# A change to a kernel

A Trainium2 kernel in Tile. Each change is traced through the code before it is run; then its result is given, and at the end why.

## The inputs

From the reference program:

~~~python
D_MODEL = 2048
BATCH = 1
SEQ = 512
DEPTH = 1
N_META = 16
D_MIX = D_MODEL
ATTN_WIDTH = D_MIX // 2
MLSTM_WIDTH = D_MIX - ATTN_WIDTH
ATTN_HEAD_DIM = 64
ATTN_HEADS = ATTN_WIDTH // (2 * ATTN_HEAD_DIM)
ATTN_V_DIM = 2 * ATTN_HEAD_DIM
ROPE_THETA = 10000.0
Q_BLOCK = 128
PAD_LEN = Q_BLOCK - N_META
MLSTM_HEADS = 4
MLSTM_V_DIM = MLSTM_WIDTH // MLSTM_HEADS
MLSTM_QK_DIM = MLSTM_V_DIM // 2
MLSTM_CHUNK = 64
CONV_WIDTH = 4
FORGET_BIAS_INIT = 3.0
PEER_HEADS = 8
PEER_N_KEYS = 128
PEER_N_EXPERTS = PEER_N_KEYS * PEER_N_KEYS
PEER_SUB_DIM = 128
PEER_KEY_DIM = 2 * PEER_SUB_DIM
PEER_TOPK = 16
PEER_TOK_BLOCK = 128
EPS = 1e-6
NEG = -1e30
IN_SIZES = (
    ATTN_HEADS * 2 * ATTN_HEAD_DIM,
    ATTN_HEADS * 2 * ATTN_HEAD_DIM,
    ATTN_HEADS * ATTN_V_DIM,
    MLSTM_HEADS * MLSTM_QK_DIM,
    MLSTM_HEADS * MLSTM_QK_DIM,
    MLSTM_HEADS * MLSTM_V_DIM,
    MLSTM_HEADS * MLSTM_V_DIM,
    MLSTM_HEADS,
    MLSTM_HEADS,
)
IN_COLS = sum(IN_SIZES)
def setup_inputs(seed: int = 0) -> dict:
    key = jax.random.key(seed)
    ks = jax.random.split(key, 18)
    f32 = jnp.float32
    nrm = lambda k, shape, scale: scale * jax.random.normal(k, shape, f32)
    return {
        'x': nrm(ks[0], (BATCH, SEQ, D_MODEL), 1.0),
        'meta_tokens': nrm(ks[1], (N_META, D_MODEL), 1.0),
        'norm_mix_w': 1.0 + nrm(ks[2], (DEPTH, D_MODEL), 0.02),
        'w_in': nrm(ks[3], (DEPTH, D_MODEL, IN_COLS), D_MODEL ** -0.5),
        'attn_lambda_qk': nrm(ks[4], (DEPTH, 4, ATTN_HEAD_DIM), 0.1),
        'attn_subln_w': 1.0 + nrm(ks[5], (DEPTH, ATTN_V_DIM), 0.02),
        'mlstm_conv_w': nrm(ks[6], (DEPTH, CONV_WIDTH, 2 * MLSTM_HEADS * MLSTM_QK_DIM), CONV_WIDTH ** -0.5),
        'mlstm_conv_b': nrm(ks[7], (DEPTH, 2 * MLSTM_HEADS * MLSTM_QK_DIM), 0.02),
        'mlstm_i_b': nrm(ks[8], (DEPTH, MLSTM_HEADS), 0.1),
        'mlstm_f_b': FORGET_BIAS_INIT + nrm(ks[9], (DEPTH, MLSTM_HEADS), 0.5),
        'mlstm_norm_w': 1.0 + nrm(ks[10], (DEPTH, MLSTM_WIDTH), 0.02),
        'w_out': nrm(ks[11], (DEPTH, D_MIX, D_MODEL), D_MIX ** -0.5),
        'norm_ffn_w': 1.0 + nrm(ks[12], (DEPTH, D_MODEL), 0.02),
        'peer_w_q': nrm(ks[13], (DEPTH, D_MODEL, PEER_HEADS * PEER_KEY_DIM), D_MODEL ** -0.5),
        'peer_sub_keys': nrm(ks[14], (DEPTH, PEER_HEADS, 2, PEER_N_KEYS, PEER_SUB_DIM), PEER_SUB_DIM ** -0.5),
        'peer_u': nrm(ks[15], (DEPTH, PEER_N_EXPERTS, D_MODEL), D_MODEL ** -0.5),
        'peer_v': nrm(ks[16], (DEPTH, PEER_N_EXPERTS, D_MODEL), D_MODEL ** -0.5),
        'norm_final_w': 1.0 + nrm(ks[17], (D_MODEL,), 0.02),
    }
def setup_inputs(seed=0):
    import zlib
    import numpy as np
    out = dict(_drawn_inputs(seed))
    spreads = {}
    factors = {'norm_mix_w': 2.743,
     'attn_lambda_qk': 8.0,
     'attn_subln_w': 5.126,
     'mlstm_conv_b': 8.0,
     'mlstm_i_b': 64.0,
     'mlstm_norm_w': 8.0,
     'norm_ffn_w': 8.0,
     'peer_w_q': 6.42,
     'peer_sub_keys': 6.43,
     'peer_u': 7.066,
     'peer_v': 6.408,
     'norm_final_w': 8.004}
    for name, (base, spread) in spreads.items():
        noise = np.random.default_rng([zlib.crc32(name.encode()), seed]).standard_normal(out[name].shape)
        drawn = base * np.exp(spread * noise) if base else spread * noise
        out[name] = __import__('jax').numpy.asarray(drawn.astype(out[name].dtype))
    for name, factor in factors.items():
        out[name] = (out[name] * factor).astype(out[name].dtype)
    return out
~~~

## The kernel

This version passes the check below. Parts that the changes do not touch are left out, as marked.

~~~python
import math
from contextlib import ExitStack
import numpy as np
import concourse.bass as bass
from concourse import mybir
F = mybir.dt.float32
R = mybir.dt.float32r
BF = mybir.dt.bfloat16
U32 = mybir.dt.uint32
I32 = mybir.dt.int32
AF = mybir.ActivationFunctionType
OP = mybir.AluOpType
AX = mybir.AxisListType
PSUM = bass.MemoryType.PSUM
DRAM = bass.MemoryType.DRAM
D = 2048
KD = 16
S = 512
NM = 16
T = S + NM
TB = 4
NH = 8
MH = 4
PH = 8
TOPK = 16
NK = 128
EPS = 1e-6
LAMBDA_INIT = 0.8 - 0.6 * math.exp(0.0)
# ... lines 29 to 45 stand in the diff
    a = [list(p) for p in ap.ap]
    return bass.AP(tensor=ap.tensor, offset=ap.offset, ap=a[:1] + [[0, n]] + a[1:])
def body(tc, I, out):
    nc = tc.nc
    top = ExitStack()
    with top:
        top.enter_context(tc.manual_schedule(engines={mybir.EngineType.PE}))
        cp = top.enter_context(tc.tile_pool(name="cp", bufs=1))
# ... lines 54 to 60 stand in the diff
            raw = raw or load_half(src, name)
            hi = wp.tile([128, 8, 128], R, name="hi" + name, tag="whi")
            lo = wp.tile([128, 8, 128], R, name="lo" + name, tag="wlo")
            nc.scalar.copy(hi, raw)
            eng.tensor_tensor(lo, raw, hi.bitcast(F), op=OP.subtract)
            return hi, lo
        def split_tile(src, name):
            return [split_half(src[b], f"{name}_{b}") for b in range(2)]
        def mm3(ps, w, k, xh, xl, cs):
            hi, lo = w[k // 8]
            a, b = hi[:, k % 8, :], lo[:, k % 8, :]
            nc.tensor.matmul(ps, a, xh[k][:, cs], start=(k == 0), stop=False)
            nc.tensor.matmul(ps, b, xh[k][:, cs], start=False, stop=False)
            nc.tensor.matmul(ps, a, xl[k][:, cs], start=False, stop=(k == KD - 1))
        def rsqrt_small(dst, src, scale, shape):
            nc.vector.tensor_scalar(dst, src, scale, EPS, op0=OP.mult, op1=OP.add)
            nc.gpsimd.tensor_tensor(dst, dst, neghalf[:shape[0], :shape[1]], op=OP.pow)
        def big(kind, k, n):
            return bp.tile([128, T], R, name=f"{kind}{k}", tag=f"b{n}")[:, :S if kind[0] != "x" else T]
        ident = cp.tile([128, 128], F, name="ident")
        nc.scalar.dma_start(ident, I["c_ident"])
        nmw = cp.tile([128, KD], F, name="nmw")
        nc.scalar.dma_start(nmw, I["nmw"])
        nfw = cp.tile([128, KD], F, name="nfw")
        neghalf = cp.tile([128, 16], F, name="neghalf")
# ... lines 86 to 93 stand in the diff
        pmm = sP.enter_context(tc.tile_pool(name="pmm", bufs=2, space=PSUM))
        sT = ExitStack()
        psx = sT.enter_context(tc.tile_pool(name="psx", bufs=6, space=PSUM))
        sC = ExitStack()
        mc = sC.enter_context(tc.tile_pool(name="mc", bufs=1))
        gi = mc.tile([MH, T], F, name="gi")
        gx = mc.tile([MH, T], F, name="gx")
        xh = [big("xh", k, k) for k in range(KD)]
        xl = [big("xl", k, KD + k) for k in range(KD)]
        halves = ((0, 272), (272, 256))
        wz = I["wz"]
# ... lines 105 to 109 left out
        xs = sX.enter_context(tc.tile_pool(name="xs", bufs=1, side="right"))
        sX.enter_context(tc.manual_schedule(engines={mybir.EngineType.Activation, mybir.EngineType.DVE,
                                                     mybir.EngineType.Pool}))
# ... lines 113 to 119 left out
        def sq(eng, nm, c):
            p = xt[nm].shape[0]
            x = xt[nm][:, 1024 * c:1024 * c + 1024]
            jk = xs.tile([p, 1024], BF, name="sq", tag="sq", bufs=4)
            acc = st[nm][:, c:c + 1]
# ... lines 125 to 132 left out
        def scale(eng, nm, c):
# ... lines 134 to 138 left out
        def evac(k, pk, hf):
            c0, n = halves[hf]
# ... lines 141 to 143 left out
        def gate_mm(ps, hf, k):
            c0, n = halves[hf]
            mm3(ps[:, :n], w[0], k, xh, xl, slice(c0, c0 + n))
        def gate_evac(ps, hf):
            c0, n = halves[hf]
# ... lines 149 to 184 left out
        gp = [pmm.tile([128, 512], F, name="psg0", tag="mm") for _ in range(2)]
# ... lines 186 to 223 left out
        L = locals()
        sX.close()
        sT.close()
        psc = sP.enter_context(tc.tile_pool(name="psc", bufs=2, space=PSUM))
        pms = sP.enter_context(tc.tile_pool(name="pms", bufs=2, space=PSUM))
        L["psc"], L["pms"] = psc, pms
        sM = ExitStack()
# ... lines 231 to 238 left out
def mixer(tc, I, L):
    nc = tc.nc
    (wsplit, mm3, rsqrt_small, xh, xl, mixT, ident, mc, pmm, psc, pms, gi, gx, halves, w) = (
        L[n] for n in ("wsplit", "mm3", "rsqrt_small", "xh", "xl", "mixT", "ident", "mc", "pmm", "psc", "pms",
                       "gi", "gx", "halves", "w"))
    with tc.tile_pool(name="wk", bufs=1, reuse_waits="tile") as wk:
# ... lines 245 to 257 left out
        for dst, src, n in ((mka, I["c_mka"], 128), (mkm, I["c_mkm"], S)):
# ... lines 259 to 271 left out
        nc.vector.tensor_reduce(ls, lt, axis=AX.X, op=OP.add)
# ... lines 273 to 282 left out
            t = wk.tile([MH, T], F, name="gt", tag="a")
# ... lines 284 to 408 left out
                po = pms.tile([128, 128], F, name="po", tag="ms")
# ... lines 410 to 413 left out
                jk = wk.tile([128, 256], BF, name="jk", tag="jk")
# ... lines 415 to 449 left out
        def mlstm(h, st):
# ... lines 451 to 456 left out
            for j in (4, 0, 1, 2, 3):
# ... lines 458 to 463 left out
                else:
                    nc.scalar.activation(wt[:, t0:t0 + 128], mb[:, 1, t0:t0 + 128], AF.Exp, bias=ub[:, j, h:h + 1],
                                         scale=-1.0)
                    if j < 3:
                        nc.scalar.activation(wt[:, t0 + 128:], mb[:, 0, t0 + 128:], AF.Exp, bias=ub[:, j, h:h + 1],
                                             scale=-1.0)
# ... lines 470 to 478 left out
            for i in range(TB):
# ... lines 480 to 486 left out
                jk = wk.tile([128, 256], BF, name="jk", tag="jk")
# ... lines 488 to 499 left out
            for e in range(2):
                pt = pms.tile([128, S], F, name="pth", tag="ms")
# ... lines 502 to 507 left out
        side = []
# ... lines 509 to 527 left out
        def half_evac(kind, h, part, st, ps, c0, n, last):
# ... lines 529 to 549 left out
            elif kind == "m":
# ... lines 551 to 561 left out
                else:
# ... lines 563 to 566 left out
                    if last:
                        def vn(e=part - 2, vT=st["v"]):
# ... lines 569 to 584 left out
        idx = 0
        side.append(gates())
        for kind, h in SEQ:
            st = {}
            for part in range({"g": 1, "a": 3, "m": 4, "o": 2}[kind]):
# ... lines 590 to 592 left out
                for hf, (c0, n) in enumerate(hv if kind != "g" else ()):
                    ps = pmm.tile([128, 512], F, name="ps", tag="mm")
                    for k in range(KD):
                        mm3(ps[:, :n], w[idx], k, xh, xl, slice(c0, c0 + n))
                        if (k % 3 < 2) if kind == "o" and h > 2 else k % (4 if n < 512 else 2) == (3 if n < 512 else 1):
                            advance()
                    half_evac(kind, h, part, st, ps, c0, n, hf == len(hv) - 1)
                w.pop(idx)
                idx += 1
        while active or side:
            advance()
SEQ = [("g", 0), ("a", 0), ("m", 0), ("a", 1), ("o", 0), ("a", 2), ("m", 1), ("a", 3), ("o", 1), ("a", 4), ("m", 2),
       ("a", 5), ("m", 3), ("a", 6), ("a", 7), ("o", 2), ("o", 3)]
# ... lines 606 to 612 stand in the diff
    x1p = sR.enter_context(tc.tile_pool(name="x1p", bufs=1, side="right"))
    x1 = x1p.tile([128, TB, D], F, name="x1")
    x1d = dp.tile([128, TB, D], F, name="x1d")
    ssp = x1p.tile([128, TB, 4], F, name="ssp")
    rs = x1p.tile([128, TB], F, name="rs")
    sQ = ExitStack()
    pmu = sQ.enter_context(tc.tile_pool(name="pmu", bufs=2, space=PSUM))
    h2h, h2l = [None] * KD, [None] * KD
    w = {}
    def qsplit(i):
        w[i] = split_tile(I["wq"][i], f"q{i}")
    with tc.tile_pool(name="op", bufs=1) as op_, tc.tile_pool(name="pso", bufs=6, space=PSUM) as pso:
        mh, ml, stores = {}, {}, []
        x1n = mixT.rearrange("p k s -> p (k s)").rearrange("p (b d) -> p b d", b=TB)
# ... lines 627 to 632 left out
        def transposes(k, hf):
# ... lines 634 to 636 left out
            cs = slice(256 * hf, 256 * hf + 256)
# ... lines 638 to 653 left out
        for i, (p, pr) in enumerate(seq):
            dc, tbs = passes[p]
# ... lines 656 to 659 left out
                ps = {tb: pso.tile([128, 512], F, name="po", tag="po") for tb in tbs}
# ... lines 661 to 666 left out
            hi, lo = (t.rearrange("p a b -> p (a b)") for t in ws.pop(i))
            for j in range(2):
                n = 2 * pr + j
                h, l = hi[:, 512 * j:512 * j + 512], lo[:, 512 * j:512 * j + 512]
                for tb in tbs:
                    sl = slice(128 * tb, 128 * tb + 128)
# ... lines 673 to 681 left out
            if pr == 7:
                for tb in tbs:
                    xo = x1[:, tb, 512 * dc:512 * dc + 512]
                    nc.vector.tensor_tensor(xo, xr[:, tb, :], ps[tb], op=OP.add)
                    jk = op_.tile([128, 512], F, name="jk2", tag="jk2")
                    nc.scalar.activation(jk, xo, AF.Square, accum_out=ssp[:, tb, dc:dc + 1])
                if dc == 3:
# ... lines 689 to 692 left out
                    for c in range(2):
                        for b in tbs:
                            sl = slice(1024 * c, 1024 * c + 1024)
# ... lines 696 to 699 left out
        def qunits(n):
            for _ in range(n):
                i, hf, k = units.pop(0)
                mm3(pq[i][:, 256 * hf:256 * hf + 256], w[i], k, h2h, h2l, slice(256 * hf, 256 * hf + 256))
        units = [(i, hf, k) for i, hf in ((0, 0), (1, 0), (0, 1), (1, 1)) for k in range(KD)]
        pq = [pmu.tile([128, 512], F, name="pu", tag="pu") for _ in range(2)]
        transposes(14, 0)
        transposes(15, 0)
        qsplit(1)
        for b in stores:
            nc.sync.dma_start(x1d[:, b, :], x1[:, b, :])
        qunits(QPRE)
        for k in range(KD):
# ... lines 713 to 733 stand in the diff
    up = sU.enter_context(tc.tile_pool(name="up", bufs=1))
    iota = up.tile([128, 128], F, name="iota")
    nc.scalar.dma_start(iota, I["c_iota"])
    iota4 = up.tile([128, 128, 4], BF, name="iota4")
# ... lines 738 to 765 stand in the diff
        ps = pmu.tile([128, 512], F, name="pu", tag="pu")
        nn = S if n < 16 else ND
        for k in range(KD):
            mm3(ps[:, :nn], w[n], k, h2h, h2l, slice(0, nn))
            if k == 7 and mid:
                mid()
        w.pop(n)
        return ps
    def u_chunk(c, mid=None):
        ps = step(16 + c, mid)
        at = h2p.tile([128, ND], F, name="at", tag="at", bufs=3)
        nc.scalar.activation(at, ps[:, :ND], AF.Gelu)
        nc.scalar.dma_start(Ad[c // 4, :, c % 4, :], at)
    with tc.tile_pool(name="tk", bufs=1) as tk, \
            tc.tile_pool(name="pss", bufs=2, space=PSUM) as pss, \
            tc.tile_pool(name="ptr", bufs=3, space=PSUM) as ptr:
        ids = tk.tile([128, TB, 128], F, name="ids")
        gs = tk.tile([128, 3, 128], F, name="gs")
# ... lines 784 to 786 left out
        def topk16(jobs):
            rest_ = [tk.tile([128, 128], F, name="mr", tag="mr", bufs=3)[:, :s.shape[1]] for _, _, s in jobs]
# ... lines 789 to 794 left out
            for (v, i, s), t in zip(jobs, rest_):
                nc.vector.max(v[:, 8:16], t)
            for (v, i, s), t in zip(jobs, rest_):
                nc.vector.max_index(i[:, 8:16], v[:, 8:16], t)
        def scores(h, p, qt):
            sk = tk.tile([128, 128], F, name="sk", tag="sk", bufs=2)
            nc.scalar.dma_start(sk, I["sk"][:, 2 * h + p, :])
            ps = pss.tile([128, TB, 128], F, name="pscore", tag="ps")
            for b in range(TB):
                nc.tensor.matmul(ps[:, b, :], qt[:, 128 * b:128 * b + 128], sk, start=True, stop=True)
            sc = tk.tile([128, TB, 128], F, name="scr", tag="scr", bufs=9)
            nc.scalar.copy(sc, ps)
            hd[h, p] = sc
            if p == 1:
                first.append(head_tasks(h, 3))
                for b in range(3):
                    bg.append(head_tasks(h, b))
        def head_tasks(h, b):
            st = {}
            cs = slice(16 * h, 16 * h + 16)
            def grid(dst, lo, hi):
                o = 0
                for i in range(5):
                    n = 16 // (i + 1)
                    nc.gpsimd.tensor_tensor(dst[:, o:o + n], lo[:, :n], bcast(hi[:, i], n), op=OP.add)
                    o += n
                nc.gpsimd.tensor_tensor(dst[:, o:o + 6].rearrange("p (a c) -> p a c", c=2), bcast_mid(lo[:, :2], 3),
                                        bcast(hi[:, 5:8], 2), op=OP.add)
                nc.gpsimd.tensor_tensor(dst[:, o + 6:o + 14], hi[:, 8:16], bcast(lo[:, 0], 8), op=OP.add)
            bv = (gsel if b == 3 else gs[:, b])[:, cs]
            def t1():
                sv = tk.tile([128, 2, 16], F, name="sv", tag="sv", bufs=3)
                si = tk.tile([128, 2, 16], U32, name="si", tag="si", bufs=3)
                st["sv"], st["si"] = sv, si
                return [(sv[:, p, :], si[:, p, :], hd[h, p][:, b, :]) for p in range(2)]
            def t1b():
                sv, si = st["sv"], st["si"]
                cd = tk.tile([128, 2, NCAND], F, name="cd", tag="cd", bufs=4)
                sif = tk.tile([128, 2, 16], F, name="sif", tag="sif", bufs=3)
                nc.scalar.activation(sif[:, 0, :], si[:, 0, :], AF.Copy, scale=128.0)
                nc.scalar.copy(sif[:, 1, :], si[:, 1, :])
                grid(cd[:, 0, :], sv[:, 1, :], sv[:, 0, :])
                grid(cd[:, 1, :], sif[:, 1, :], sif[:, 0, :])
                st["cd"] = cd
            def t2():
                st["bp"] = tk.tile([128, 16], U32, name="bp", tag="bp", bufs=3)
                return [(bv, st["bp"], st["cd"][:, 0, :])]
            def t2b():
                bpb = tk.tile([128, 16], BF, name="bpb", tag="bpb", bufs=3)
                nc.vector.tensor_copy(bpb, st["bp"])
                eq = tk.tile([128, NCAND, 16], BF, name="eqb", tag="eqb", bufs=2)
                nc.vector.tensor_tensor(eq, iom, bcast_mid(bpb, NCAND), op=OP.is_equal)
                oh = tk.tile([128, NCAND, 16], F, name="oh", tag="oh", bufs=2)
                nc.gpsimd.tensor_tensor(oh, eq, bcast(st["cd"][:, 1, :], 16), op=OP.mult)
                st["oh"] = oh
            def t3():
                oh = st["oh"]
                nc.vector.tensor_reduce(ids[:, b, cs], oh.rearrange("p c k -> p k c"), axis=AX.X, op=OP.add)
                if b == 3:
                    nc.vector.tensor_copy(idx[:, cs], ids[:, 3, cs])
                    routed.append(h)
            return t1, t1b, t2, t2b, t3
        def qcopy(ps):
            qt = tk.tile([128, S], F, name="qt", tag="qt", bufs=2)
            nc.scalar.copy(qt, ps)
            return qt
        pend = [(0, qcopy(pq[0])), (1, qcopy(pq[1]))]
        def mid():
            while pend:
                n, qt = pend.pop(0)
                scores(n // 2, n % 2, qt)
        pipe = [None, None]
        def bgstep():
            q = first or bg
            cur = q.pop(0) if q else None
            a, b = pipe
            if b:
                b[4]()
            topk16((cur[0]() if cur else []) + (a[2]() if a else []))
            if cur:
                cur[1]()
            if a:
                a[3]()
            pipe[:] = [cur, pipe[0]]
        man = ExitStack()
        man.enter_context(tc.manual_schedule(engines={mybir.EngineType.DVE}))
# ... lines 881 to 897 stand in the diff
        for g in (gsel, gs[:, 0], gs[:, 1], gs[:, 2]):
            g3 = g.rearrange("p (h k) -> p h k", h=PH)
            mx = tk.tile([128, PH], F, name="gmx", tag="gmx", bufs=2)
            nc.vector.tensor_copy(mx, g3[:, :, 0])
            nc.vector.tensor_tensor(g3, g3, bcast(mx, TOPK), op=OP.subtract)
            nc.scalar.activation(g, g, AF.Exp)
            nc.vector.tensor_reduce(mx, g3, axis=AX.X, op=OP.add)
            nc.vector.reciprocal(mx, mx)
            nc.vector.tensor_tensor(g3, g3, bcast(mx, TOPK), op=OP.mult)
        iu = tk.tile([128, 3, 128], U32, name="iu", tag="scr", bufs=9)
# ... lines 908 to 933 stand in the diff
                        rest_ = r
    with tc.tile_pool(name="gk", bufs=1, reuse_waits="tile") as gk, \
            tc.tile_pool(name="psg", bufs=2, space=PSUM) as psg, \
            tc.manual_schedule(engines={mybir.EngineType.Pool}):
        stg = {}
# ... lines 939 to 953 stand in the diff
                stg[tg] = gk.tile([128, NK, TG], F, name="stg", tag="stg")
            e1, eg = ge.pop(q)
# ... lines 956 to 1154 stand in the diff
def layout(inp):
    c = np.ascontiguousarray
    f = np.float32
    d = {}
    d["x"] = c(inp["x"].reshape(S, D))
    d["meta"] = c(inp["meta_tokens"])
    w = inp["w_in"][0]
    def halved(a):
        return c(a.reshape(-1, 128, 2, D // 2).transpose(0, 2, 1, 3))
    def wtile(cols):
        return w[:, cols].reshape(KD, 128, len(cols)).transpose(1, 0, 2).reshape(128, KD * len(cols))
# ... lines 1166 to 1168 left out
    tiles = [g.reshape(KD, 128, 128).transpose(1, 0, 2).reshape(128, D)]
    r = np.arange(128)
    for kind, h in SEQ[1:]:
# ... lines 1172 to 1224 left out
~~~

## The check

Each version is built for the chip and then run in the instruction-level simulator with its race detector on. The run must end, and the outputs must be finite and agree with the reference within bounds. A version can fail by a data race, a semaphore race, a deadlock, NaN or inf, wrong values, a read of memory that it has not written, or a refusal by the build. The simulator fills memory that was never written with NaN and refuses most reads of bytes that still belong to an earlier tile. Tile gives a tile its slot at its first write; tiles of one tag take their slots in the order in which the code first writes them, while other ready work may be reordered; a deadlock over slots is found when the kernel is built.

## Change 1, to the kernel above

~~~diff
--- before.py
+++ after.py
@@ -29,17 +29,20 @@
 TG = 32
 NCAND = 50
 NWARM = 20
-GC = 8
-UTAIL = 4
-DTAIL = 4
-VG0 = 8
-VG1 = 22
+UTAIL = 6
 VLA = 2
 VLL = 6
-PLA = 4
 GLAG = 8
 QPRE = 24
-ND = 384
+NB = 32
+NQ = 128 // NB
+SB = 128 // NQ
+ND = S - 128 - NB
+GROUPS = [8] + [16] * 7 + [8]
+NJ = 2 * (128 + SB)
+JU = 150
+AR = 20
+AR1 = 8
 def bcast(ap, n):
     return bass.AP(tensor=ap.tensor, offset=ap.offset, ap=[list(a) for a in ap.ap] + [[0, n]])
 def bcast_mid(ap, n):
@@ -54,7 +57,7 @@
         wp = top.enter_context(tc.tile_pool(name="wp", bufs=5))
         dp = top.enter_context(tc.tile_pool(name="dp", bufs=1, space=DRAM))
         def load_half(src, name, rawp=None):
-            raw = (rawp or wp).tile([128, 8, 128], F, name="raw" + name, tag="raw", bufs=5 if rawp else 3)
+            raw = (rawp or wp).tile([128, 8, 128], F, name="raw" + name, tag="raw", bufs=3)
             nc.sync.dma_start(raw, src.rearrange("p (k c) -> p k c", k=8))
             return raw
         def split_half(src, name, raw=None, eng=nc.vector):
@@ -86,8 +89,6 @@
         nc.gpsimd.memset(neghalf, -0.5)
         nc.scalar.activation(neghalf[:, 0:1], neghalf[:, 0:1], AF.Square, scale=1.0)
         nc.gpsimd.memset(neghalf[:, 0:1], -0.5)
-        wsel = cp.tile([128, 128], F, name="wsel")
-        ids2 = cp.tile([128, 128], I32, name="ids2")
         sB = ExitStack()
         bp = sB.enter_context(tc.tile_pool(name="bp", bufs=1))
         sP = ExitStack()
@@ -606,7 +607,6 @@
 def rest(tc, I, out, L):
     nc = tc.nc
     wp, dp, mixT, ident, nfw = L["wp"], L["dp"], L["mixT"], L["ident"], L["nfw"]
-    wsel, ids2 = L["wsel"], L["ids2"]
     split_half, load_half, split_tile, mm3, rsqrt_small, big = (
         L[n] for n in ("split_half", "load_half", "split_tile", "mm3", "rsqrt_small", "big"))
     sR = ExitStack()
@@ -713,21 +713,33 @@
             transposes(k, 1)
             qunits(1)
         qunits(len(units))
+    hB = dp.tile([NB, D], F, name="hB")
+    hn = []
+    for b in range(2):
+        cs = slice(1024 * b, 1024 * b + 1024)
+        t = wp.tile([128, 8, 128], F, name="nfr", tag="raw", bufs=3).rearrange("p a b -> p (a b)")
+        src = I["nfr"][0:1, cs]
+        nc.sync.dma_start(t, bass.AP(tensor=src.tensor, offset=src.offset, ap=[[0, 128], [1, 1024]]))
+        t2 = wp.tile([128, 8, 128], F, name="hB", tag="raw", bufs=3).rearrange("p a b -> p (a b)")
+        nc.vector.tensor_tensor(t2[128 - NB:], x1n[128 - NB:, 2, cs], t[128 - NB:], op=OP.mult)
+        nc.scalar.dma_start(hB[:, cs], t2[128 - NB:])
+        nc.vector.tensor_tensor(t, x1n[:, 3, cs], t, op=OP.mult)
+        hn.append(t)
+    sR.close()
+    L["sM"].close()
+    sG = ExitStack()
+    gr = sG.enter_context(tc.tile_pool(name="gr", bufs=1, side="right"))
+    gsel = gr.tile([128, 128], F, name="gsel")
+    idx = gr.tile([128, 128], I32, name="idx")
+    act = gr.tile([128, 128], F, name="act")
+    wB = gr.tile([128, SB], F, name="wB")
+    idxB = gr.tile([128, SB], I32, name="idxB")
+    actB = gr.tile([128, SB], F, name="actB")
+    h2n = gr.tile([128, D], F, name="h2n", tag="h2n")
+    for b in range(2):
+        nc.scalar.copy(h2n[:, 1024 * b:1024 * b + 1024], hn[b])
     sD = ExitStack()
     h2p = sD.enter_context(tc.tile_pool(name="h2p", bufs=1))
-    h2n = h2p.tile([128, D], F, name="h2n")
-    for b in range(2):
-        t = wp.tile([128, 8, 128], F, name="nfr", tag="raw", bufs=3)
-        src = I["nfr"][0:1, 1024 * b:1024 * b + 1024]
-        nc.sync.dma_start(t.rearrange("p a b -> p (a b)"),
-                          bass.AP(tensor=src.tensor, offset=src.offset, ap=[[0, 128], [1, 1024]]))
-        nc.vector.tensor_tensor(h2n[:, 1024 * b:1024 * b + 1024], x1n[:, 3, 1024 * b:1024 * b + 1024],
-                                t.rearrange("p a b -> p (a b)"), op=OP.mult)
-    sR.close()
-    L["sM"].close()
-    gsel = h2p.tile([128, 128], F, name="gsel")
-    idx = h2p.tile([128, 128], I32, name="idx")
-    act = h2p.tile([128, 128], F, name="act")
     Gd = dp.tile([ND // TG, 128, NK + 4, TG], F, name="Gd")
     Ad = dp.tile([NK // 4, 128, 4, ND], F, name="Ad")
     sU = ExitStack()
@@ -738,28 +750,50 @@
     nc.vector.tensor_copy(iota4, bcast(iota, 4))
     n1T = up.tile([128, ND], BF, name="n1T")
     n2T = up.tile([128, ND], BF, name="n2T")
-    gp = up.tile([128, 3, ND], F, name="gp")
+    gp = up.tile([128, 3, ND], BF, name="gp")
+    g0 = up.tile([128, ND], F, name="g0")
     bg, first, routed = [], [], []
-    ugs = {}
-    def dgather(k):
-        ug = ugs[k] = up.tile([128, D], F, name="ug", tag="ug", bufs=3)
-        nc.gpsimd.indirect_dma_start(out=ug, out_offset=None, in_=I["un"],
-                                     in_offset=bass.IndirectOffsetOnAxis(ap=idx[:, k:k + 1], axis=0))
-    def dmul(k):
-        ug = ugs.pop(k)
-        nc.vector.scalar_tensor_tensor(ug, ug, 1.0, h2n, op0=OP.mult, op1=OP.mult, accum_out=act[:, k:k + 1])
+    jobs = [("d", k) for k in range(128)] + [("D", k) for k in range(SB)]
+    jobs += [("A", k) for k in range(SB)] + [("a", k) for k in range(128)]
+    rows, nj, acc, own = {}, [0, 0], {"d": h2n}, {"d": act, "D": actB, "a": act, "A": wB}
+    def gather(j):
+        kind, k = jobs[j]
+        t = rows[j] = gr.tile([128, D], F, name="ug", tag="ug", bufs=3)
+        ix = idx if kind in "da" else idxB
+        nc.gpsimd.indirect_dma_start(out=t, out_offset=None, in_=I["un" if kind in "dD" else "vn"],
+                                     in_offset=bass.IndirectOffsetOnAxis(ap=ix[:, k:k + 1], axis=0))
+    def work(j):
+        kind, k = jobs[j]
+        t = rows.pop(j)
+        o = own[kind][:, k:k + 1]
+        if kind in "dD":
+            nc.vector.scalar_tensor_tensor(t, t, 1.0, acc[kind], op0=OP.mult, op1=OP.mult, accum_out=o)
+            if j in (127, 127 + SB):
+                nc.scalar.activation(own[kind], own[kind], AF.Gelu)
+            return
+        if k == 0:
+            if kind == "A":
+                acc["A"] = gr2[0].tile([128, D], F, name="yB", tag="h2nB")
+                nc.vector.tensor_tensor(wB, wB, actB, op=OP.mult)
+                nc.vector.tensor_tensor(act, act, gsel, op=OP.mult)
+            else:
+                acc["a"] = gr.tile([128, D], F, name="y3", tag="h2n")
+            nc.vector.tensor_scalar(acc[kind], t, o, None, op0=OP.mult)
+        else:
+            nc.vector.scalar_tensor_tensor(acc[kind], t, o, acc[kind], op0=OP.mult, op1=OP.add)
+    def run(n, ready=NJ):
+        while nj[1] < min(n, ready):
+            while nj[0] < min(ready, nj[1] + 3):
+                gather(nj[0])
+                nj[0] += 1
+            work(nj[1])
+            nj[1] += 1
+        while nj[0] < min(ready, nj[1] + 3):
+            gather(nj[0])
+            nj[0] += 1
+    gr2 = []
     sp = [I["wq"][i] for i in range(16)] + [I["u"][c] for c in range(NK)]
     w[2] = split_tile(sp[2], "d2")
-    nd = [0, 0]
-    def dfetch():
-        while nd[0] < 128 and nd[0] - nd[1] < 3:
-            dgather(nd[0])
-            nd[0] += 1
-    def dots(n):
-        while nd[1] < min(n, 128):
-            dfetch()
-            dmul(nd[1])
-            nd[1] += 1
     def step(n, mid=None):
         if n + 1 < len(sp):
             w[n + 1] = split_tile(sp[n + 1], f"d{n + 1}")
@@ -881,17 +915,12 @@
         for n in range(2, 16):
             ps = step(n, mid)
             pend.append((n, qcopy(ps)))
-            for _ in range(1 + n % 2):
-                bgstep()
+            bgstep()
         ci = 0
         while bg or first or pend or any(pipe):
             u_chunk(ci, mid)
-            if len(routed) < PH:
-                bgstep()
-                if len(routed) == PH:
-                    dfetch()
-            elif ci % 2:
-                dots(nd[1] + 2)
+            if ci % 2 and len(routed) > 1:
+                run(nj[1] + 1, 16 * len(routed) - 16 if len(routed) < PH else 128)
             else:
                 bgstep()
             ci += 1
@@ -908,26 +937,30 @@
         n1s = tk.tile([128, 3, 128], F, name="n1s", tag="scr", bufs=9)
         n2s = tk.tile([128, 3, 128], F, name="n2s", tag="scr", bufs=9)
         nc.vector.tensor_copy(iu, ids[:, 0:3, :])
+        for q in range(NQ):
+            ps_, cs = slice(NB * q, NB * q + NB), slice(SB * q, SB * q + SB)
+            nc.vector.tensor_copy(idxB[ps_], ids[128 - NB:, 2, cs])
+            nc.vector.tensor_copy(wB[ps_], gs[128 - NB:, 2, cs])
         ju = tk.tile([128, 3, 128], U32, name="ju", tag="scr", bufs=9)
         nc.vector.tensor_scalar(ju, iu, 7, None, op0=OP.logical_shift_right)
         nc.vector.tensor_copy(n1s, ju)
         nc.vector.tensor_scalar(iu, iu, 127, None, op0=OP.bitwise_and)
         nc.vector.tensor_copy(n2s, iu)
-        man.close()
         u_chunk(ci)
         ci += 1
         for src, dst in ((n1s, n1T), (n2s, n2T), (gs, None)):
             pt = ptr.tile([128, ND], F, name="ptt", tag="ptt")
             for b in range(3):
-                nc.tensor.transpose(pt[:, 128 * b:128 * b + 128], src[:, b, :], ident)
+                n = min(128, ND - 128 * b)
+                nc.tensor.transpose(pt[:, 128 * b:128 * b + n], src[:n, b, :], ident[:n, :n])
             if dst is not None:
                 nc.scalar.copy(dst, pt)
             else:
                 rest_ = pt
                 for i in range(3):
-                    gb = tk.tile([128, ND], BF, name="gb", tag="scr", bufs=9)
-                    nc.scalar.copy(gb, rest_)
-                    nc.scalar.copy(gp[:, i, :], gb)
+                    nc.scalar.copy(gp[:, i, :], rest_)
+                    if i == 0:
+                        nc.scalar.copy(g0, gp[:, 0, :])
                     if i < 2:
                         r = tk.tile([128, ND], F, name="gr", tag="scr", bufs=9)
                         nc.vector.tensor_tensor(r, rest_, gp[:, i, :], op=OP.subtract)
@@ -939,15 +972,16 @@
         ge = {}
         def ebuild(q):
             t0 = 4 * q
-            e1 = gk.tile([128, 128, 4], BF, name="e1", tag="e1", bufs=2)
-            eq = gk.tile([128, 128, 4], BF, name="eq", tag="eq", bufs=2)
-            eg = gk.tile([128, 4, 3, 128], BF, name="eg", tag="eg", bufs=2)
-            nc.vector.tensor_tensor(e1, iota4, bcast_mid(n1T[:, t0:t0 + 4], 128), op=OP.is_equal)
-            nc.vector.tensor_tensor(eq, iota4, bcast_mid(n2T[:, t0:t0 + 4], 128), op=OP.is_equal)
+            e = gk.tile([128, 2, 128, 4], BF, name="e", tag="e", bufs=2)
+            eg = gk.tile([128, 2, 128, 4], BF, name="eg", tag="eg", bufs=2)
+            ea = gk.tile([128, 4, 128], BF, name="ea", tag="ea", bufs=2)
+            nc.vector.tensor_tensor(e[:, 0], iota4, bcast_mid(n1T[:, t0:t0 + 4], 128), op=OP.is_equal)
+            nc.vector.tensor_tensor(e[:, 1], iota4, bcast_mid(n2T[:, t0:t0 + 4], 128), op=OP.is_equal)
+            for i in range(2):
+                nc.vector.tensor_tensor(eg[:, i], e[:, 1], bcast_mid(gp[:, 1 + i, t0:t0 + 4], 128), op=OP.mult)
             for j in range(4):
-                for i in range(3):
-                    nc.scalar.activation(eg[:, j, i, :], eq[:, :, j], AF.Copy, scale=gp[:, i, t0 + j:t0 + j + 1])
-            ge[q] = e1, eg
+                nc.scalar.activation(ea[:, j, :], e[:, 1, :, j], AF.Copy, scale=g0[:, t0 + j:t0 + j + 1])
+            ge[q] = e[:, 0], [ea.rearrange("p j n -> p n j"), eg[:, 0], eg[:, 1]]
         def gbuild(q):
             tg, r = divmod(4 * q, TG)
             if r == 0:
@@ -956,199 +990,266 @@
             pg = psg.tile([128, 4, 128], F, name="pg", tag="pg")
             for j in range(4):
                 for i in range(3):
-                    nc.tensor.matmul(pg[:, j, :], e1[:, :, j], eg[:, j, i, :], start=(i == 0), stop=(i == 2))
+                    nc.tensor.matmul(pg[:, j, :], e1[:, :, j], eg[i][:, :, j], start=(i == 0), stop=(i == 2))
             nc.scalar.copy(stg[tg][:, :, r:r + 4], pg.rearrange("p j n -> p n j"))
             if r + 4 == TG:
                 nc.sync.dma_start(Gd[tg, :, 0:NK, :], stg[tg])
-        ng, n0 = 0, nd[1]
+        gr2.append(sG.enter_context(tc.tile_pool(name="gr2", bufs=1, side="right")))
+        acc["D"] = gr2[0].tile([128, D], F, name="h2nB", tag="h2nB")
+        for q in range(NQ):
+            nc.scalar.dma_start(acc["D"][NB * q:NB * q + NB], hB)
+        ng, n0, c0 = 0, nj[1], ci
         ebuild(0)
+        def pace(c):
+            run(n0 + int((c + 1 - c0) * (JU - n0) / (NK - c0)))
         for c in range(ci, NK - UTAIL):
             u_chunk(c)
-            dots(n0 + (c + 1 - ci) * (128 - n0) / (NK - UTAIL - DTAIL - ci))
             while ng < min(ND // 4, (c + 1 - ci) * (ND // 4) / (NK - 12 - ci)):
                 gbuild(ng)
                 ng += 1
                 if ng < ND // 4:
                     ebuild(ng)
+            pace(c)
     sU.close()
-    nc.scalar.activation(act, act, AF.Gelu)
-    nc.vector.tensor_tensor(wsel, act, gsel, op=OP.mult)
-    nc.vector.tensor_copy(ids2, idx)
     with ExitStack() as sV:
         vp = sV.enter_context(tc.tile_pool(name="vp", bufs=1, side="right", reuse_waits="tile"))
-        NG = NK // GC
+        pool_order = sV.enter_context(tc.manual_schedule(engines={mybir.EngineType.Pool}))
+        g0s = [sum(GROUPS[:g]) for g in range(len(GROUPS) + 1)]
         gts, ats, tms, A = {}, {}, {}, {}
         def p_load(q):
             if q >= NK:
                 return
             if q % 4 == 0:
-                gts[q // 4] = vp.tile([128, ND // TG, 4 * TG], F, name="gt", tag="gt", bufs=3)
+                gts[q // 4] = vp.tile([128, ND // TG, 4 * TG], F, name="gt", tag="gt", bufs=2)
                 nc.scalar.dma_start(gts[q // 4], Gd[:, :, q:q + 4, :].rearrange("a p c t -> p a (c t)"))
             if q % 2 == 0:
                 ats[q // 2] = vp.tile([128, 2, ND], F, name="av", tag="av", bufs=2)
                 nc.scalar.dma_start(ats[q // 2], Ad[q // 4, :, q % 4:q % 4 + 2, :])
         def p_mul(q):
-            if q >= NK:
-                return
             tm = vp.tile([128, ND], F, name="tm", tag="tm", bufs=2)
             nc.vector.tensor_tensor(tm.rearrange("p (a t) -> p a t", t=TG),
                                     ats[q // 2][:, q % 2, :].rearrange("p (a t) -> p a t", t=TG),
                                     gts[q // 4][:, :, TG * (q % 4):TG * (q % 4) + TG], op=OP.mult)
             tms[q] = tm
         def p_split(q):
-            if q >= NK:
-                return
             tm = tms.pop(q)
-            ah = vp.tile([128, ND], R, name="ah", tag="ah", bufs=2 * GC - 1)
-            al = vp.tile([128, ND], R, name="al", tag="al", bufs=2 * GC - 1)
+            pool, n = (vp, AR1) if q % AR < AR1 else (vr[0], AR - AR1)
+            ah = pool.tile([128, ND], R, name="ah", tag="ah", bufs=n)
+            al = pool.tile([128, ND], R, name="al", tag="al", bufs=n)
             nc.scalar.copy(ah, tm)
             nc.vector.tensor_tensor(al, tm, ah.bitcast(F), op=OP.subtract)
             A[q] = (ah, al)
-        vord = [(g, dc, pr) for g in range(NG) for dc in range(4) for pr in range(GC // 2)]
+        NG = len(GROUPS)
+        vord = []
+        for g in range(NG - 1):
+            vord += [(g, dc, pr, c) for dc in range(2) for pr in range(GROUPS[g] // 2) for c in range(2)]
+        nlast = len(vord)
+        vord += [(NG - 1, dc, pr, 0) for dc in range(4) for pr in range(GROUPS[-1] // 2)]
         vs, vraw = {}, {}
         vr = [None]
         def vload(i):
             if i < len(vord):
-                g, dc, pr = vord[i]
-                vraw[i] = load_half(I["v"][(GC * g) // 2 + pr, dc], "v",
-                                    None if i % 8 < 3 and i < len(vord) - 32 else vr[0])
+                g, dc, pr, c = vord[i]
+                vraw[i] = load_half(I["v"][g0s[g] // 2 + pr, dc if g == NG - 1 else 2 * dc + c], "v",
+                                    None if i % 6 < 3 and i < nlast - 4 else vr[0])
         def vsplit(i):
             if i < len(vord):
                 vs[i] = split_half(None, "v", vraw.pop(i))
-        with tc.manual_schedule(engines={mybir.EngineType.Pool}):
-            for q in range(GC + PLA):
-                p_load(q)
-                if q < GC:
-                    p_mul(q)
-                    p_split(q)
+        prep = {}
+        def plan(t, f, q):
+            prep.setdefault(t, []).append((f, q))
+        free, t0 = [], 0
+        for g in range(NG - 1):
+            n = GROUPS[g]
+            free += [t0 + n + 2 * (j // 2) + 2 for j in range(n)]
+            t0 += 2 * n
+        for q in range(GROUPS[0], NK):
+            g = max(x for x in range(NG) if g0s[x] <= q)
+            m, n = q - g0s[g], GROUPS[g - 1]
+            base = 2 * g0s[g - 1]
+            t = base + (2 * n * m) // GROUPS[g]
+            t = max(t, free[q - AR] if q >= AR else 0, base - 4)
+            assert t < 2 * g0s[g], (q, t)
+            plan(t, p_mul, q)
+            plan(t, p_split, q)
+            plan(t, p_load, q + 3)
+        pro = [(p_load, q) for q in range(4)]
+        for q in range(GROUPS[0]):
+            pro += [(p_mul, q), (p_split, q)]
+            if q:
+                pro.append((p_load, q + 3))
         for c in range(NK - UTAIL, NK):
             if c == NK - 1:
                 for i in range(VLA):
                     vload(i)
                     vsplit(i)
             u_chunk(c)
+            for _ in range(-(-len(pro) // (NK - c))):
+                f, q = pro.pop(0)
+                f(q)
+            pace(c)
+        assert not pro
         sQ.close()
         sD.close()
         L["sB"].close()
         vy = sV.enter_context(tc.tile_pool(name="vy", bufs=1, reuse_waits="tile"))
         vr[0] = sV.enter_context(tc.tile_pool(name="vr", bufs=1, reuse_waits="tile"))
         psy = sV.enter_context(tc.tile_pool(name="psy", bufs=8, space=PSUM))
-        sV.enter_context(tc.manual_schedule(engines={mybir.EngineType.Pool, mybir.EngineType.DVE}))
-        y = vy.tile([128, TB, D], F, name="y")
-        vgs = {}
-        def vgather(k):
-            vg = vgs[k] = vy.tile([128, D], F, name="vg", tag="vg", bufs=3)
-            nc.gpsimd.indirect_dma_start(out=vg, out_offset=None, in_=I["vn"],
-                                         in_offset=bass.IndirectOffsetOnAxis(ap=ids2[:, k:k + 1], axis=0))
-        def vaxpy(k):
-            vg = vgs.pop(k)
-            if k == 0:
-                nc.vector.tensor_scalar(y[:, 3, :], vg, wsel[:, 0:1], None, op0=OP.mult)
-            else:
-                nc.vector.scalar_tensor_tensor(y[:, 3, :], vg, wsel[:, k:k + 1], y[:, 3, :], op0=OP.mult, op1=OP.add)
+        yT = vy.tile([128, KD, ND], F, name="yT")
+        fold = vy.tile([128, 128], F, name="fold")
+        nc.gpsimd.memset(fold, 0.0)
+        for q in range(NQ):
+            r = slice(NB * q, NB * q + NB)
+            nc.scalar.copy(fold[r, 128 - NB:], ident[r, r])
+        Y = {}
         xrs = {}
         def rload(q):
             xrs[q] = vy.tile([128, D // 2], F, name="xr2", tag="jk3")
-            nc.sync.dma_start(xrs[q], x1d[:, q // 2, 1024 * (q % 2):1024 * (q % 2) + 1024])
+            nc.sync.dma_start(xrs[q], x1d[:, 3, 1024 * q:1024 * q + 1024])
         def radd(q):
-            yo = y[:, q // 2, 1024 * (q % 2):1024 * (q % 2) + 1024]
+            Y[3] = acc["a"]
+            yo = Y[3][:, 1024 * q:1024 * q + 1024]
             nc.vector.tensor_tensor(yo, yo, xrs.pop(q), op=OP.add)
+        def yload(tb):
+            Y[tb] = gr.tile([128, D], F, name=f"y{tb}", tag="ug", bufs=3)
+            nc.sync.dma_start(Y[tb], x1d[:, tb, :])
         nl = []
-        last = len(vord) - 4
         c3 = D - 512
         ssq = vy.tile([128, TB, 4], F, name="ssq3")
         rms = vy.tile([128, TB], F, name="rms3")
         def square(tb, dc):
             jk = vy.tile([128, D // 2], F, name="jk3", tag="jk3")
-            nc.scalar.activation(jk[:, :512], y[:, tb, 512 * dc:512 * dc + 512], AF.Square,
+            nc.scalar.activation(jk[:, :512], Y[tb][:, 512 * dc:512 * dc + 512], AF.Square,
                                  accum_out=ssq[:, tb, dc:dc + 1])
         def part(tb, dc):
             square(tb, dc)
-            yo = y[:, tb, 512 * dc:512 * dc + 512]
+            yo = Y[tb][:, 512 * dc:512 * dc + 512]
             nc.gpsimd.tensor_tensor(yo, yo, nl[dc // 2][:, 512 * (dc % 2):512 * (dc % 2) + 512], op=OP.mult)
         def head(tb):
             for dc in range(3):
                 part(tb, dc)
         def finish(tb):
             r = rms[:, tb:tb + 1]
+            y = Y[tb]
             square(tb, 3)
             nc.vector.tensor_reduce(r, ssq[:, tb, :], axis=AX.X, op=OP.add)
             rsqrt_small(r, r, 1.0 / D, (128, 1))
-            nc.scalar.activation(y[:, tb, 0:1024], y[:, tb, 0:1024], AF.Copy, scale=r)
-            nc.vector.tensor_scalar(y[:, tb, 1024:c3], y[:, tb, 1024:c3], r, None, op0=OP.mult)
-            nc.vector.scalar_tensor_tensor(y[:, tb, c3:], y[:, tb, c3:], r, nl[1][:, 512:], op0=OP.mult, op1=OP.mult)
+            nc.scalar.activation(y[:, 0:1024], y[:, 0:1024], AF.Copy, scale=r)
+            nc.vector.tensor_scalar(y[:, 1024:c3], y[:, 1024:c3], r, None, op0=OP.mult)
+            nc.vector.scalar_tensor_tensor(y[:, c3:], y[:, c3:], r, nl[1][:, 512:], op0=OP.mult, op1=OP.mult)
             for b in range(2):
                 nc.sync.dma_start(out[128 * tb:128 * tb + 128, 1024 * b:1024 * b + 1024],
-                                  y[:, tb, 1024 * b:1024 * b + 1024])
-        def vmm(i, tb, hi, lo):
-            g, dc, pr = vord[i]
+                                  y[:, 1024 * b:1024 * b + 1024])
+        def halves_of(hi, lo, j):
+            return (t.rearrange("p a b -> p (a b)")[:, 512 * j:512 * j + 512] for t in (hi, lo))
+        def tmm(i, banks, hi, lo):
+            g, hf, pr, c = vord[i]
+            n = GROUPS[g]
+            for dt in range(4):
+                po = banks[4 * c + dt][:, :ND]
+                for j in range(2):
+                    ah, al = A[g0s[g] + 2 * pr + j]
+                    h, l = (t[:, 128 * dt:128 * dt + 128] for t in halves_of(hi, lo, j))
+                    nc.tensor.matmul(po, h, ah, start=(pr + j == 0), stop=False)
+                    nc.tensor.matmul(po, l, ah, start=False, stop=False)
+                    nc.tensor.matmul(po, h, al, start=False, stop=(2 * pr + j == n - 1))
+        def yadd(i, banks):
+            g, hf, pr, c = vord[i]
+            for dt in range(4):
+                yo = yT[:, 8 * hf + 4 * c + dt, :]
+                po = banks[4 * c + dt][:, :ND]
+                if g == 0:
+                    nc.scalar.copy(yo, po)
+                else:
+                    nc.vector.tensor_tensor(yo, yo, po, op=OP.add)
+        def seed(po, tb, dc):
+            if tb == 2:
+                nc.tensor.matmul(po, fold, acc["A"][:, 512 * dc:512 * dc + 512], start=True, stop=False)
+            n = min(128, ND - 128 * tb)
+            for d in range(4):
+                nc.tensor.matmul(po[:n, 128 * d:128 * d + 128], yT[:, 4 * dc + d, 128 * tb:128 * tb + n], ident,
+                                 start=(tb < 2 and d == 0), stop=False)
+        def vmm(i, po, tb, hi, lo):
+            g, dc, pr, _ = vord[i]
+            n = min(128, ND - 128 * tb)
+            sl = slice(128 * tb, 128 * tb + n)
             for j in range(2):
-                ah, al = A[GC * g + 2 * pr + j]
-                h = hi.rearrange("p a b -> p (a b)")[:, 512 * j:512 * j + 512]
-                l = lo.rearrange("p a b -> p (a b)")[:, 512 * j:512 * j + 512]
-                sl = slice(128 * tb, 128 * tb + 128)
-                nc.tensor.matmul(ps[tb], ah[:, sl], h, start=(pr + j == 0), stop=False)
-                nc.tensor.matmul(ps[tb], ah[:, sl], l, start=False, stop=False)
-                nc.tensor.matmul(ps[tb], al[:, sl], h, start=False, stop=(2 * pr + j == GC - 1))
-        def vadd(tb, g, dc):
-            yo = y[:, tb, 512 * dc:512 * dc + 512]
-            if g == 0:
-                nc.vector.tensor_copy(yo, ps[tb])
-            else:
-                nc.vector.tensor_tensor(yo, yo, ps[tb], op=OP.add)
-        nv, ngv, nl_ = 0, 0, [VLA]
-        res = [(f, q) for q in range(6) for f in (rload, radd)]
-        tail = [(rload, 6), (radd, 6), (rload, 7), (radd, 7), (head, 3), (finish, 3)]
-        for i, (g, dc, pr) in enumerate(vord[:last]):
+                ah, al = A[g0s[g] + 2 * pr + j]
+                h, l = halves_of(hi, lo, j)
+                nc.tensor.matmul(po[:n], ah[:, sl], h, start=False, stop=False)
+                nc.tensor.matmul(po[:n], ah[:, sl], l, start=False, stop=False)
+                nc.tensor.matmul(po[:n], al[:, sl], h, start=False, stop=(2 * pr + j == GROUPS[g] - 1))
+        def vadd(tb, po, dc):
+            yo = Y[tb][:, 512 * dc:512 * dc + 512]
+            nc.vector.tensor_tensor(yo, yo, po, op=OP.add)
+        nl_ = [VLA]
+        tail = [(rload, 0), (radd, 0), (rload, 1), (radd, 1), (head, 3), (finish, 3)]
+        last = len(vord) - GROUPS[-1] // 2
+        adds = None
+        for i, (g, hf, pr, c) in enumerate(vord[:last]):
             while nl_[0] <= i + VLL:
                 vload(nl_[0])
                 nl_[0] += 1
             vsplit(i + VLA)
             if i >= last - 2:
                 vsplit(i + VLA + 2)
-            if pr == 0:
-                ps = [psy.tile([128, 512], F, name="py", tag="py") for _ in range(ND // 128)]
-            hi, lo = vs.pop(i)
-            for tb in range(ND // 128):
-                vmm(i, tb, hi, lo)
-            if dc == 3:
-                for j in range(2):
-                    A.pop(GC * g + 2 * pr + j)
-            if pr == GC // 2 - 1:
-                for tb in range(ND // 128):
-                    vadd(tb, g, dc)
-                    if g == NG - 1:
-                        part(tb, dc)
-            if i % 2 == 0:
-                p_load(i // 2 + GC + PLA)
-                p_mul(i // 2 + GC)
-            else:
-                p_split(i // 2 + GC)
-            while nv < min(128, (i - VG0) * 128 / (len(vord) - VG1)):
-                if ngv < 128 and ngv - nv < 3:
-                    vgather(ngv)
-                    ngv += 1
-                else:
-                    vaxpy(nv)
-                    nv += 1
-            if i == last - 28:
+            if adds is not None:
+                yadd(*adds)
+                adds = None
+            if i == nlast - 8:
                 for b in range(2):
                     t = wp.tile([128, 8, 128], F, name="nlw", tag="raw", bufs=3)
                     src = I["nlw"][0:1, 1024 * b:1024 * b + 1024]
                     nl.append(t.rearrange("p a b -> p (a b)"))
                     nc.sync.dma_start(nl[b], bass.AP(tensor=src.tensor, offset=src.offset, ap=[[0, 128], [1, 1024]]))
-            steps = res if i >= last - 64 and i % 3 == 0 and res else tail if nv == 128 else None
-            if steps:
-                f, tb = steps.pop(0)
-                f(tb)
-        assert not res and not tail
-        ps = [psy.tile([128, 512], F, name="py", tag="py") for _ in range(ND // 128)]
-        g = NG - 1
+            if g < NG - 1:
+                if pr == 0:
+                    if c == 0:
+                        banks = {}
+                    for dt in range(4):
+                        banks[4 * c + dt] = psy.tile([128, 512], F, name="py", tag="py")
+                tmm(i, banks, *vs.pop(i))
+                if pr == GROUPS[g] // 2 - 1:
+                    adds = (i, banks)
+                for f, q in prep.get(i, ()):
+                    f(q)
+                run(n1 + -(-(i + 1) * (NJ - n1) // (nlast - 3))) if i else None
+                if hf == 1 and c == 1:
+                    for j in range(2):
+                        A.pop(g0s[g] + 2 * pr + j)
+                if i == nlast - 1:
+                    assert nj[1] == NJ
+                    for tb in range(3):
+                        yload(tb)
+            else:
+                dc = hf
+                if pr == 0:
+                    ps = []
+                    for tb in range(3):
+                        ps.append(psy.tile([128, 512], F, name="py", tag="py"))
+                        seed(ps[tb], tb, dc)
+                hi, lo = vs.pop(i)
+                for tb in range(3):
+                    vmm(i, ps[tb], tb, hi, lo)
+                if pr == GROUPS[g] // 2 - 1:
+                    for tb in range(3):
+                        vadd(tb, ps[tb], dc)
+                        part(tb, dc)
+                if tail:
+                    f, tb = tail.pop(0)
+                    f(tb)
+            if i == 0:
+                n1 = nj[1]
+        assert not tail and adds is None
         for tb in range(3):
-            for pr in range(GC // 2):
-                vmm(last + pr, tb, *vs[last + pr])
-            vadd(tb, g, 3)
+            po = psy.tile([128, 512], F, name="py", tag="py")
+            seed(po, tb, 3)
+            for pr in range(GROUPS[-1] // 2):
+                vmm(last + pr, po, tb, *vs[last + pr])
+            vadd(tb, po, 3)
             finish(tb)
+    man.close()
+    sG.close()
 CHUNKS = []
 for _k, _h in SEQ:
     CHUNKS += {"a": [_h], "o": [8 + 2 * _h, 9 + 2 * _h]}.get(_k, [])
~~~

### Trace

1. Hunks in order.
- Constants: `UTAIL=6`, `NB=32`, `NQ=4`, `SB=32`, `ND=352`, `GROUPS` (9 groups, sum 128), `NJ=320`, `JU=150`, `AR=20`, `AR1=8`.
- `load_half`: tag `raw` has 3 slots in every pool.
- `wsel`, `ids2` leave `cp`, and their unpacking leaves `rest`.
- New DRAM tile `hB` [32,2048]; four `raw` tiles in `wp`; `sR`, `sM` close; right pool `gr` with `gsel, idx, act, wB, idxB, actB, h2n`.
- `gp` becomes bf16, `g0` fp32; job list with `gather/work/run` on tag `ug` (3 slots); tags `h2n`, `h2nB`.
- Routing loop: one `bgstep` per q tile; `run` starts when `len(routed) > 1`.
- Copies into `idxB`, `wB` by quadrant; `man.close()` moves to the end; transposes narrowed to `n`.
- `ebuild`: tiles `e, eg, ea`.
- `gbuild` operands; pool `gr2` opened inside `gk`'s block; V phase rewritten: `yT`, `fold`, `ah/al` over two pools, `prep`, `seed`, 8 banks of `psy`, `Y` on tag `ug`.

2. The `raw` tiles in `wp`. The loop allocates in write order t(0), t2(0), t(1), t2(1), and 3 slots exist. First writers:
- t(0): `nc.sync.dma_start(t, ...)`, slot A.
- t2(0): `tensor_tensor(t2[128 - NB:], ...)` on DVE, slot B.
- t(1): DMA, slot C.
- t2(1): DVE, needs a fourth turn.

Does t2(1) wait on something that waits on it? t2(0) is released after `dma_start(hB[:, cs], t2[...])`, which needs only the DVE write for b=0. t(0) is released after `nc.scalar.copy(h2n[:, 0:1024], hn[0])`. That copy writes `h2n` in `gr`, on the right side, opened after `sR.close()`; its bytes can be those of `x1`. `x1`'s readers (the `x1d` stores, the norm) precede this block. `x1n` is a view of `mixT`, not of `x1p`. ACT's copy of hn[0] needs nothing from t2(1), unless `gr` lies on `mixT` bytes. Without that reuse t(0) frees even under strict rotation onto slot A. If `gr` reused `mixT` bytes, slot B still frees through the `hB` DMA. The lines that place `mixT` are left out. No cycle shows in the printed lines.

3. Partitions of those products. `t2[96:]`, `x1n[96:,2,cs]`, `t[96:]` all start at 96. `hB` is written for both halves before `dma_start(acc["D"][...], hB)` reads it four times, filling partitions 0..127. `t[96:]` is read before `t` is overwritten in place, in program order under Tile's tracking.

4. Early `run`. `ready = 16*len(routed) - 16` for fewer than 8 heads. `first` receives heads in order, so `routed` is 0,1,...; with 2 routed, gathers 0..15 read `idx[:, 0:16]`, written in `t3`. At 8 routed, ready is 128. Job 127 triggers Gelu on `act` after all 128 columns are accumulated. Jobs 128+ run only in `pace`, after `idxB` and `acc["D"]` exist. Gather j+3 takes the slot of job j, whose `work` is issued before it; `run` keeps `nj[0] <= nj[1]+3`, and Pool waits on an earlier DVE op only.

Does `scr` (9 slots) choke with one `bgstep` per tile? During n=2..15 there are 14 steps and scores for tiles up to about 14 are written. Each `sc` lives until head tasks for b=3,0,1,2 have run `topk16`. By hand: step n=2's `mid` scores tiles 0,1 (head 0); step n≥3 scores tile n−1. Head h completes at n=2h+2. bgsteps: n=2 first(0); 3 bg(0,0); 4 first(1); 5 bg(0,1); 6 first(2); 7 bg(0,2), freeing tiles 0,1; 8 first(3); 9 bg(1,0); 10 first(4); 11 bg(1,1); 12 first(5); 13 bg(1,2), freeing tiles 2,3; 14 first(6); 15 bg(2,0).

5. Live `scr` count at each write. Before tile m is written at step n=m+1:
- n=10 writes tile 9: live 2..8 plus 9 = 8.
- n=11 writes tile 10: live 2..10 = 9.
- n=12 writes tile 11: live 2..11 = 10, one more than `bufs=9`.

Tile 11 needs tile 2 or 3 released. Their last reader is `topk16` of bg(1,2), traced in the `bgstep` after step 13. The write is `nc.scalar.copy(sc, ps)` on ACT. The `bufs=9` line is printed and unchanged; the old pacing of 1.5 steps per tile drained faster.

6. Is that wait a cycle? DVE order is fixed here: `man.enter_context(tc.manual_schedule(engines={DVE}))`. DVE's order is: bgstep after step 12 = first(5), whose `t1` reads `hd[5,1]`, tile 11; later, after step 13, bg(1,2). So DVE's `max` on tile 11 at n=12 waits for ACT's copy into tile 11. That copy waits for a slot. The nine live tiles 2..10 are released only by bg(1,2) (n=13) or later tasks, all behind first(5) on DVE. The cycle is: first(5) on DVE → tile 11 write → slot of tile 2/3 → bg(1,2) on DVE → behind first(5).

7. The count rechecked. `pend` starts with tiles 0,1. In step 2, `mid` at k=7 pops both; `scores(0,1)` appends first(0) and bg(0,0..2). Then `pend.append((2,...))` and bgstep: `q = first or bg` pops first(0). Step 3 scores tile 2, p=0; bgstep takes bg(0,0). Step 4 scores tile 3, first(1) appended and popped. So even n takes first(n/2−1), odd n takes one bg entry: n=3,5,7 for head 0; 9,11,13 for head 1. Step 12 scores tile 11 = (h=5, p=1). Confirmed. `t1` returns `hd[h,p][:, b, :]` for both p, so both tiles of head 1 are read at bg(1,2). Tiles 2,3 (head 1), 4..9 (heads 2..4), 10 = nine tiles. For the old pacing, odd n ran two bg entries: head 0 done at n=5, head 1 at n=7, head 2 at n=11 (entries 7,8 at n=9, entry 9 at n=11); at n=11 tile 10 is written with 4..10 live = 7, at n=12 tiles 6..11 = 6. The passing constant fits the old pacing and not the new one. Part of `topk16` is left out, yet its source `s` is the `sc` slice and must be read on DVE there, as the printed `max_index` with `rest_` implies. The two elided regions around the loop are covered by the diff, which shows no change to `scr`.

8. Remaining places, briefly.
- `tensor_copy(idxB[ps_], ids[96:, 2, cs])`: one input, 32 partitions, quadrant to quadrant; whether the builder accepts it the Trainium skill does not say.
- `gr2` opens inside the `gk` block and closes later with `sG`; it lies on the right side. `man` now closes after nested schedules end. Both are traced after the routing loop.
- Transposes: b=2 has n=96, columns 256..351, covering `pt` [128,352].
- `seed`: tb=2 starts with `fold` over the whole bank; tb<2 starts at d=0 and later columns overwrite cleared bits. `fold[32q+i, 96+i]=1` sums the four slot groups into tokens 96..127.
- `prep` assert: q=8 gives t=0 <16; q=20, g=1, m=12: t=max(12, free[0]=10)=12 <16; q=23: 15 vs free[3]=12. q=24: base 16, free[4]=14. q=28: t=24, free[8]=16+16+2=34 <48. q=39: 46 vs free[19]=44. Holds.
- PSUM: `psy` 8 banks after `sQ.close()`; `pmm`'s closing is left out.
- `adds` at i=nlast−1 is flushed at i=nlast before `seed` reads `yT`.

9. Weighing. The `scr` cycle of steps 5–7 is independent of timing: ten tiles are needed at step 12 with nine slots, and DVE's fixed order puts the reader of tile 11 before the releasing reader. A slot deadlock is found at build. An operand or pool-order refusal during tracing could precede it, but none is established from printed lines. The forecast is a deadlock over the `scr` slots.

Verdict before the run: it deadlocks (chance of passing: 7 in 100).

### Result

The version deadlocked.

~~~text
DeadlockException: Deadlock detected!
Tile ug_10963 (needed by I-10966, InstDMACopy from kernel.py::763) is waiting for a slot of tag 'ug' (without tag= or offset=, a tile's tag is its name) of pool 'gr' (bufs=3); all of that tag's slots are held by ug_10950, ug_10954, ug_10958.
Tile rawd15_1_10535 (needed by I-10536, InstDMACopy from kernel.py::61) is waiting for a slot of tag 'raw' of pool 'wp' (bufs=3); all of that tag's slots are held by rawd14_0_10411, rawd14_1_10417, rawd15_0_10529.
Tile scr_10336 (needed by I-10337, InstTensorCopy from kernel.py::840) is waiting for a slot of tag 'scr' (without tag= or offset=, a tile's tag is its name) of pool 'tk' (bufs=9); all of that tag's slots are held by scr_10099, scr_10218, scr_9271, scr_9388, scr_9507, scr_9625, scr_9744, scr_9862, scr_9981.
Tile sk_10803 (needed by I-10804, InstDMACopy from kernel.py::835) is waiting for a slot of tag 'sk' (without tag= or offset=, a tile's tag is its name) of pool 'tk' (bufs=2); all of that tag's slots are held by sk_10566, sk_10685.
If the tiles on a line above must be live at the same time, raise bufs= for their tag or give some of them another tag.
  line 1322, in kernel: with tile.TileContext(nc) as tc:
~~~

## Trying a fix

Steps 5 to 7 found this fault: `scr_10336`, awaited by the `InstTensorCopy` at line 840, is tile 11, and the nine listed holders are tiles 2 to 10. The new single `bgstep()` sets it off. Twelve slots would be needed by `first(7)`, so the fix restores the drain rate.

~~~diff
--- before.py
+++ after.py
@@ -916,5 +916,6 @@
             ps = step(n, mid)
             pend.append((n, qcopy(ps)))
-            bgstep()
+            for _ in range(1 + n % 2):
+                bgstep()
         ci = 0
         while bg or first or pend or any(pipe):
~~~

Odd tiles drain two background tasks again. Heads 0 to 3 are then finished by n=13, so only tiles 8 to 15 are live at `first(7)`: eight against nine slots. The `ug`, `raw` and `sk` waits should go with the blocked DVE order. The early gathers, the regrouping and the new tail stay. The risk is a fault hidden behind the deadlock: tight SBUF, or the never-stopped partitions 96 to 127 in the last banks. Passing is somewhat likelier than not. Chance of passing: 62 in 100.

The patched version stopped with an error in the simulator.

~~~text
RuntimeError: Attempt to read from psum tensor py_32206 but that data is in the middle of an accumulation group. 
~~~

### A second try, on top of the first

The run shows that the slot deadlock is gone; a fault it hid now appears. The message says that `py_32206`, a tile of tag `py`, is read inside an open accumulation group. For tb=2, `seed` opens the group with `fold` on all 128 partitions and `stop=False`. `ND - 256` is 96, so the ident products and every `vmm` reach only `po[:96]`, and the last stop covers those. `vadd` then reads all 128, and partitions 96 to 127 were never stopped. The other `py` groups stop over what is read. A repair must supply a closing product over the whole tile, after the last `vmm`. Putting 0.5 in `fold` and issuing its product first and last gives that, with the same sum, no extra tile and both call sites mended through `vadd`.

~~~diff
--- before.py
+++ after.py
@@ -1102,5 +1102,5 @@
         for q in range(NQ):
             r = slice(NB * q, NB * q + NB)
-            nc.scalar.copy(fold[r, 128 - NB:], ident[r, r])
+            nc.scalar.activation(fold[r, 128 - NB:], ident[r, r], AF.Copy, scale=0.5)
         Y = {}
         xrs = {}
@@ -1180,6 +1180,8 @@
                 nc.tensor.matmul(po[:n], ah[:, sl], h, start=False, stop=False)
                 nc.tensor.matmul(po[:n], ah[:, sl], l, start=False, stop=False)
-                nc.tensor.matmul(po[:n], al[:, sl], h, start=False, stop=(2 * pr + j == GROUPS[g] - 1))
+                nc.tensor.matmul(po[:n], al[:, sl], h, start=False, stop=(tb < 2 and 2 * pr + j == GROUPS[g] - 1))
         def vadd(tb, po, dc):
+            if tb == 2:
+                nc.tensor.matmul(po, fold, acc["A"][:, 512 * dc:512 * dc + 512], start=False, stop=True)
             yo = Y[tb][:, 512 * dc:512 * dc + 512]
             nc.vector.tensor_tensor(yo, yo, po, op=OP.add)
~~~

For tb=2 one start and one stop now each span the full tile, and the two halves add exactly to `acc["A"]` folded onto tokens 96 to 127; rows 0 to 95 of the tile receive zeros. No SBUF or PSUM is added. The tb<2 groups start on 128 columns and stop on 512; if that also counts as open, the error stays. Otherwise little follows these reads, so passing is the likelier outcome. Chance of passing: 80 in 100.

The patched version passed the check.

The run confirms that both repairs together pass the check, though the patched version was not run on a chip. The patch cures the deadlock by giving up the change's single `bgstep()` per tile. It closes the open group with one more `fold` product for each `dc`. The second try says that a repair must supply a closing product over the whole tile. That asks too much: the check needs only that partitions 96 to 127, which `vadd` reads too, are no longer in an open group. The early gathers and the regrouped last phase stay. No run tested the second repair's three edits separately, and the printed lines show no other place to mend.

## Why change 1 failed

A slot of `sc` is free here once every reader of its tile is done, and the description of the check says that a slot deadlock is found when the kernel is built. The manual schedule of DVE fixes the order of the readers. Before the change, `range(1 + n % 2)` kept the peak at eight live `scr` tiles.

The second fault has its own rule: a bank may be read in this simulator only where no accumulation group is still open. The stop on partitions 0 to 95 does not stop 96 to 127. In the kernel before the change, `ND` was 384, so the first and the last product of each `py` group covered the same 128 partitions. Per the Trainium skill's page on PSUM, the flag for the last product has no observable effect on the hardware. The two halves of `fold` give the same sum there as one whole product. So the second repair only quiets the simulator's check: it changes the point at which the group counts as stopped, and not what the products add up to.

On a chip. The build stops while the instructions are being ordered, so no program exists and nothing reaches a chip.

The trace in hindsight. The verdict was right. Steps 5 to 7 decided it, with ten live tiles at step 12 against `bufs=9`.

Step 4 has a false claim: "Jobs 128+ run only in `pace`". `pace` stops at `JU=150`, and the `run` call in the V loop carries the jobs on to `NJ=320`.

Step 7 is wrong that the diff shows no change to `scr`: it removes the `gb` tile of that tag, which lies after the routing loop and does not alter the count. That step also rested on the partly left-out `topk16`, and step 2 on the left-out placement of `mixT`.

Step 8 followed the starts and the sums of `seed` but not the stops, and so missed the second fault. Its sums and its flush of `adds` agree with the patched version's pass. The message came from the ordering of the instructions, so no refusal during tracing came first and the `prep` assert held.

To carry over. When a change slows or reorders the consumer steps of a software pipeline on an engine with a fixed manual order, count the live tiles of each tag at every write, step by step, against `bufs`. Check whether the reader that frees the oldest tile is traced after a reader of the new one. When a change narrows the products of an accumulation group, check that its stops together cover all the partitions and columns that are read.
